# A change to a kernel

A Trainium2 kernel in raw Bass for eight cores. Each change is traced through the code before it is run; then its result is given, and at the end why.

## The inputs

From the reference program:

~~~python
D_MODEL = 1024
BATCH = 32
SEQ = 256
DEPTH = 2
DEC_BATCH = 4
DEC_SEQ = 1024
GRID_W = 64
W_MIX = D_MODEL
W_RET = 3 * D_MODEL // 8
H_RET = 6
DK_RET = W_RET // H_RET
DV_RET = W_RET // H_RET
W_SSD = 3 * D_MODEL // 8
P_SSD = 64
H_SSD = W_SSD // P_SSD
N_SSD = 128
G_SSD = 2
SSD_CONV = 4
CONV_CH = W_SSD + 2 * G_SSD * N_SSD
W_LRU = W_MIX - W_RET - W_SSD
LRU_BLOCKS = 4
LRU_BW = W_LRU // LRU_BLOCKS
LRU_CONV = 4
LRU_C = 8.0
D_FF = ((8 * D_MODEL // 3 + 127) // 128) * 128
FFN_CONV = 3
CHUNK = 64
ROPE_BASE = 10000.0
EPS = 1e-6
IN_DIM = 4 * W_RET + W_SSD + CONV_CH + H_SSD + 2 * W_LRU
F32 = jnp.float32
def setup_inputs(seed: int = 0) -> dict:
    key = jax.random.key(seed)
    ks = jax.random.split(key, 40)
    nrm = lambda k, shape, s: jax.random.normal(k, shape, F32) * s
    gain = lambda k, shape: 1.0 + nrm(k, shape, 0.02)
    g0 = 1.0 - 2.0 ** (-5.0 - jnp.arange(H_RET, dtype=F32))
    ret_base = jnp.log(g0) - jnp.log1p(-g0)
    dt0 = jnp.exp(jax.random.uniform(ks[16], (DEPTH, 2, H_SSD), F32, math.log(1e-3), math.log(1e-1)))
    u0 = jax.random.uniform(ks[26], (DEPTH, 2, W_LRU), F32, 0.9, 0.999)
    a0 = u0 ** (1.0 / LRU_C)
    return {
        "x_prompt": nrm(ks[0], (BATCH, SEQ, D_MODEL), 1.0),
        "x_sample": nrm(ks[1], (DEC_BATCH, DEC_SEQ, D_MODEL), 1.0),
        "c": nrm(ks[2], (DEC_BATCH, D_MODEL), 1.0),
        "c_ctx": nrm(ks[3], (D_MODEL,), 1.0),
        "state_ret": nrm(ks[4], (DEC_BATCH, DEPTH, 2, H_RET, DK_RET, DV_RET), 1.0),
        "state_ssd": nrm(ks[5], (DEC_BATCH, DEPTH, 2, H_SSD, N_SSD, P_SSD), 0.1),
        "state_lru": nrm(ks[6], (DEC_BATCH, DEPTH, 2, W_LRU), 0.5),
        "w_ada": nrm(ks[7], (DEPTH, D_MODEL, 6 * D_MODEL), 0.5 * D_MODEL ** -0.5),
        "b_ada": nrm(ks[8], (DEPTH, 6 * D_MODEL), 0.01),
        "norm1_g": gain(ks[9], (DEPTH, D_MODEL)),
        "norm2_g": gain(ks[10], (DEPTH, D_MODEL)),
        "w_in": nrm(ks[11], (DEPTH, D_MODEL, IN_DIM), D_MODEL ** -0.5),
        "ret_decay": ret_base + nrm(ks[12], (DEPTH, 2, H_RET), 0.1),
        "ret_norm_g": gain(ks[13], (DEPTH, W_RET)),
        "ssd_conv_w": nrm(ks[14], (DEPTH, SSD_CONV, CONV_CH), SSD_CONV ** -0.5),
        "ssd_conv_b": nrm(ks[15], (DEPTH, CONV_CH), 0.01),
        "ssd_dt_bias": dt0 + jnp.log(-jnp.expm1(-dt0)),
        "ssd_a_log": jnp.log(jax.random.uniform(ks[17], (DEPTH, 2, H_SSD), F32, 1.0, 16.0)),
        "ssd_d": gain(ks[18], (DEPTH, H_SSD)),
        "ssd_norm_g": gain(ks[19], (DEPTH, W_SSD)),
        "lru_conv_w": nrm(ks[20], (DEPTH, LRU_CONV, W_LRU), LRU_CONV ** -0.5),
        "lru_conv_b": nrm(ks[21], (DEPTH, W_LRU), 0.01),
        "lru_w_a": nrm(ks[22], (DEPTH, 2, LRU_BLOCKS, LRU_BW, LRU_BW), LRU_BW ** -0.5),
        "lru_b_a": nrm(ks[23], (DEPTH, 2, W_LRU), 0.01),
        "lru_w_x": nrm(ks[24], (DEPTH, 2, LRU_BLOCKS, LRU_BW, LRU_BW), LRU_BW ** -0.5),
        "lru_b_x": nrm(ks[25], (DEPTH, 2, W_LRU), 0.01),
        "lru_lambda": jnp.log(a0) - jnp.log1p(-a0),
        "w_out": nrm(ks[27], (DEPTH, W_MIX, D_MODEL), W_MIX ** -0.5),
        "ffn_w_up": nrm(ks[28], (DEPTH, D_MODEL, 2 * D_FF), D_MODEL ** -0.5),
        "ffn_conv_w": nrm(ks[29], (DEPTH, FFN_CONV, 2 * D_FF), FFN_CONV ** -0.5),
        "ffn_conv_b": nrm(ks[30], (DEPTH, 2 * D_FF), 0.01),
        "ffn_w_down": nrm(ks[31], (DEPTH, D_FF, D_MODEL), D_FF ** -0.5),
        "final_norm_g": gain(ks[32], (D_MODEL,)),
    }
~~~

## The kernel

This version passes the check below. Parts that the changes do not touch are left out, as marked.

~~~python
import numpy as np
from contextlib import ExitStack
import concourse.bass as bass
import concourse.mybir as mybir
from concourse.bass_utils import run_bass_kernel_spmd
F32 = mybir.dt.float32
BF16 = mybir.dt.bfloat16
AF = mybir.ActivationFunctionType
ALU = mybir.AluOpType
AX = mybir.AxisListType
D = 1024
L = 2
NSEG = 6
SEGT = 256
T = NSEG * SEGT
# ... lines 16 to 20 left out
W_LRU = 256
# ... lines 22 to 27 stand in the diff
PK_FCW, PK_FCB, PK_RDEC, PK_DTB, PK_ALOG, PK_SSDD = 128, 260, 304, 322, 334, 346
NPK = 352
CT_P, CT_N, CT_I, CT_E, NCT = 0, 384, 768, 1280, 1284
def piece_list():
    pl = []
    for i in range(12):
        pl.append((("ada", i), "w_ada", i * 512, 512, D))
    for pi, nm in enumerate(("q", "k", "v", "g")):
# ... lines 36 to 41 left out
    for fc in range(8):
# ... lines 43 to 47 left out
    for fc in range(8):
# ... lines 49 to 52 left out
    for (name, srcn, col0, ncols, K) in piece_list():
# ... lines 54 to 65 left out
    def tick(self, name, *key, by=1):
        sem = self.sem(name)
        self.count[name] += by
        assert (name, key) not in self.value, (name, key)
        self.value[name, key] = self.count[name]
        return sem, by
# ... lines 72 to 74 left out
    def at(self, name, *key):
        return self.sem(name), (self.known[name, key] if self.known else 1)
# ... lines 77 to 79 left out
    def wait_ge(self, sem, value):
        if value > self.met.get(id(sem), 0):
            self.met[id(sem)] = value
            self.e.wait_ge(sem, value)
class Arena:
    def __init__(self, nc, base=16512, limit=229344):
        self.nc, self.base, self.top, self.limit, self.n, self.peak = nc, base, base, limit, 0, base
    def alloc(self, name, shape, dt):
        nbytes = int(np.prod(shape[1:])) * (4 if dt == F32 else 2)
        off = (self.top + 31) // 32 * 32
        assert off + nbytes <= self.limit, f"SBUF overflow allocating {name}: {off + nbytes}"
        self.top = off + nbytes
        self.peak = max(self.peak, self.top)
        self.n += 1
        return self.nc.alloc_sbuf_tensor_at(f"{name}_{self.n}", list(shape), dt, offset=off)
    def mark(self):
        return self.top
    def release(self, m):
        self.top = m
def bc(ap, shape):
    return ap.to_broadcast(list(shape))
class Obj:
    pass
def emit(known):
    nc = bass.Bass("TRN2", target_bir_lowering=False)
    din = lambda name, shape: nc.dram_tensor(name, list(shape), F32, kind="ExternalInput").ap()
    dout = lambda name, shape: nc.dram_tensor(name, list(shape), F32, kind="ExternalOutput").ap()
    xT_d = din("xT", [D, T])
# ... lines 108 to 117 left out
    ctab_d = din("ctab", [128, NCT])
    POFF, WTOT = piece_offsets()
    wpk_d = din("wpk", [L, 128, WTOT])
# ... lines 121 to 124 left out
    with ExitStack() as st:
        M = Marks(nc, st, known)
        at, tick = M.at, M.tick
        AR = Arena(nc)
        pd = [st.enter_context(nc.psum_tensor(f"psd{i}", [128, 1024], F32)) for i in range(4)]
        ps = [pd[i // 2][:, (i % 2) * 512:(i % 2 + 1) * 512] for i in range(8)]
        xT = AR.alloc("xT", [128, 8, T], F32)
# ... lines 132 to 144 stand in the diff
        rmask = AR.alloc("rmask", [128, 6, 384], F32)
# ... lines 146 to 151 left out
        epsT = AR.alloc("epsT", [128, 1], F32)
        quarter = AR.alloc("quarter", [128, 1], F32)
# ... lines 154 to 159 stand in the diff
        top = AR.mark()
# ... lines 161 to 163 left out
        def layout(nseg):
# ... lines 165 to 190 left out
            proj = AR.mark()
# ... lines 192 to 227 left out
            proj = AR.mark()
# ... lines 229 to 242 left out
            AR.release(top)
            Z.Sbf = AR.alloc("Sbfs", [128, nch, 2, 384], BF16)
            B.ssd = Z
# ... lines 246 to 281 stand in the diff
        def stage_end(q, e, me, *k):
            if me != "sp":
                e.drain().then_inc(*tick(f"end_{me}", *k))
            for other in ("pe", "act", "dve", "pool"):
                if other != me:
                    q.wait_ge(*at(f"end_{other}", *k))
            for o in OUTS if k[-1] in ("retscan", "ssdscan", "lru") else ():
                if me == "sp":
                    M.note(o, "end", *k)
                q.wait_ge(*at(o, "end", *k))
# ... lines 292 to 296 left out
        def sp_ret(q, e, l, g, R, seg0, nseg):
            ntok = nseg * SEGT
            if g == 0:
                for d in range(2):
                    e.dma_start(out=R.S0[:, d, :], in_=s0ret_d[l, d]).then_inc(*tick("ld_s0", l, g, "ret", d, by=16))
                for i in range(2):
                    e.dma_start(out=R.rope[i][:], in_=rope_d[i, seg0 * SEGT:seg0 * SEGT + ntok, :].rearrange("(c p) f -> p c f", p=128)).then_inc(*tick("ld_rope", l, i, by=16))
            for n in range(nseg):
                q.wait_ge(*(at("dve_rS", l, n) if g == 0 else at("act_kv", l, g, n)))
                for d in range(2):
                    s = n if d == 0 or g == 1 else nseg - 1 - n
# ... lines 308 to 330 stand in the diff
                sp_ret(q, e, l, g, B.ret, seg0, nseg)
                stage_end(q, e, "sp", l, g, "retscan")
                q.wait_ge(*at("dve_lst", l, g))
                e.dma_start(out=olru_d[l, :, seg0:seg0 + nseg, :], in_=B.lru.lst[:]).then_inc(*tick("out_lru", l, g, by=16))
                stage_end(q, e, "sp", l, g, "lru")
                for d in range(2):
                    e.dma_start(out=B.ssd.S0[:, d, :], in_=s0ssd_d[l, d]).then_inc(*tick("ld_s0", l, g, "ssd", d, by=16))
                stage_end(q, e, "sp", l, g, "ssdproj")
                for n in range(1, nch, 2):
                    q.wait_ge(*at("dve_S", l, g, n, "new"))
                    for d in range(2):
# ... lines 342 to 348 stand in the diff
                    q.wait_ge(*at("dve_yo", tb, kc))
                    e.dma_start(out=yT_d[kc * 128:(kc + 1) * 128, tb * 512:(tb + 1) * 512], in_=yo[:, kc % 2, :]).then_inc(*tick(f"yout{kc % 2}", tb, kc, by=16))
            q.wait_ge(*at("yout0", 2, 6))
# ... lines 352 to 358 stand in the diff
                for kc in range(8):
                    q.wait_ge(*at("act_sq", *k, tb, kc))
                    if kc == 0 and tb > 0:
                        q.wait_ge(*at("act_rstd", *k, tb - 1))
                    ins = e.matmul(out=ps[1][:, :], lhsT=onesb[:], rhs=sq[:, kc, :], start=(kc == 0), stop=(kc == 7))
                    ins.then_inc(*tick("pe_sumsq", *k, tb, kc))
        def pe_ret(q, e, l, g, R, hT, nseg):
# ... lines 366 to 375 left out
            for pi, nm in enumerate(("q", "k", "v")):
                wv, wi = pe_piece(q, l, g, (nm,))
                for c in range(nch):
# ... lines 379 to 382 left out
                    for kc in range(8):
                        ins = e.matmul(out=ps[i % 5][:, 0:384], lhsT=chunk(hT, kc, c), rhs=wv[:, kc, :], start=(kc == 0), stop=(kc == 7))
                    ins.then_inc(*tick("pe_rp", *K, i))
# ... lines 386 to 392 stand in the diff
                kv = pd[n % 2]
# ... lines 394 to 396 left out
                for fc in range(3):
                    f = slice(fc * 128, (fc + 1) * 128)
                    for jb in range(2):
# ... lines 400 to 405 stand in the diff
                    q.wait_ge(*at("act_rg", *K, i - 3))
                for kc in range(8):
                    ins = e.matmul(out=ps[4 + i % 3].rearrange("p (a b) -> p a b", a=2), lhsT=wv[:, kc, fc * 128:(fc + 1) * 128], rhs=hT[:, kc, 2 * tb:2 * tb + 2, 1:257], start=(kc == 0), stop=(kc == 7))
# ... lines 409 to 421 left out
            def variance(y):
# ... lines 423 to 425 left out
                e.matmul(out=ps[5], lhsT=blk64[:], rhs=R.sq[y % 2][:], start=True, stop=True).then_inc(*tick("pe_rvar", *K, y))
            scores(0)
            for x in range(12 * ntb):
                tb, fc, s2, hp = x // 12, x // 4 % 3, x // 2 % 2, x % 2
                y, s = x // 4, 2 * tb + s2
# ... lines 431 to 436 stand in the diff
                for jb in range(2):
# ... lines 438 to 448 left out
        def pe_lru(q, e, l, g, U, hT, nseg):
            ntb = nseg // 2
            K = (l, g)
            wv, wi = pe_piece(q, l, g, ("lru",))
# ... lines 453 to 479 left out
        def pe_ssdproj(q, e, l, g, Z, hT, nseg):
            nch, ntb = nseg * 2, nseg // 2
            K = (l, g)
            wv, wi = pe_piece(q, l, g, ("dt",))
# ... lines 484 to 488 left out
            wv, wi = pe_piece(q, l, g, ("z",))
# ... lines 490 to 512 left out
            for x in range(7 * ntb):
                fc, p = divmod(x, ntb)
                if fc % 4 == 0 and p == 0:
                    wv, wi = pe_piece(q, l, g, ("xbc", fc // 4))
# ... lines 517 to 530 left out
        def pe_ssdscan(q, e, l, g, Z, nch):
# ... lines 532 to 562 left out
            for c in range(nch):
# ... lines 564 to 576 left out
                for h in range(6):
# ... lines 578 to 580 left out
                    ins = e.matmul(out=ps[3 + c % 2][:, oc], lhsT=ssdDI[:, h, :], rhs=Z.XS[:, c, oc], start=False, stop=True)
                ins.then_inc(*tick("pe_so", *K, c))
# ... lines 583 to 588 stand in the diff
            q.wait_ge(*at("ld_pool", "onesb"))
# ... lines 590 to 604 stand in the diff
                pe_ret(q, e, l, g, B.ret, hT, nseg)
                stage_end(q, e, "pe", l, g, "retscan")
                pe_lru(q, e, l, g, B.lru, hT, nseg)
                stage_end(q, e, "pe", l, g, "lru")
# ... lines 609 to 612 left out
                for fc in range(8):
                    wv, wi = pe_piece(q, l, g, ("out", fc))
                    for tb in range(ntb):
                        i = fc * ntb + tb
                        if i >= 5:
                            q.wait_ge(*at("dve_res1", l, g, i - 5))
# ... lines 619 to 627 stand in the diff
                    for j in range(4 if pi < 5 else 2):
                        for p in range(ntb):
                            for vg, (wv, wi) in enumerate(wvs):
# ... lines 631 to 639 left out
                for fc in range(8):
                    wv, wi = pe_piece(q, l, g, ("dn", fc))
# ... lines 642 to 655 left out
        def act_norm(q, e, k, bufs3, ntb, seg0, hT, Ax, sh0):
            sq, rstd, tmpx = bufs3 if len(bufs3) == 3 else (*bufs3, None)
            for tb in range(ntb):
                t0 = (seg0 + 2 * tb) * SEGT
                for kc in range(8):
                    if tb > 0:
                        q.wait_ge(*at("pe_sumsq", *k, tb - 1, kc))
                    e.activation(out=sq[:, kc, :], in_=xT[:, kc, t0:t0 + 512], func=AF.Square).then_inc(*tick("act_sq", *k, tb, kc))
                q.wait_ge(*at("pe_sumsq", *k, tb, 7))
                if tb > 0:
                    q.wait_ge(*at("dve_tmpx" if hT is not None else "dve_yo", *((*k, tb - 1, 7) if hT is not None else (tb - 1, 7))))
                e.activation(out=rstd[:], in_=ps[1][:, :], func=AF.Ln, scale=1.0 / D, bias=epsT[:]).then_inc(*tick("act_lnms", *k, tb))
                q.wait_ge(*at("act_lnms", *k, tb))
# ... lines 669 to 675 stand in the diff
            if l > 0:
# ... lines 677 to 680 left out
            q.wait_ge(*at("ld_tab", l))
# ... lines 682 to 684 left out
            e.activation(out=rcd[:].rearrange("p a b -> p (a b)"), in_=retla[:, l, 12:18], func=AF.Exp, scale=256.0).then_inc(*tick("act_tab", l, "dec"))
            q.wait_ge(*at("dve_tab", l, 5))
# ... lines 687 to 818 left out
        def act_ssdscan(q, e, l, g, Z, nch, seg0):
# ... lines 820 to 842 left out
            for c in range(nch):
# ... lines 844 to 859 left out
                e.activation(out=Z.un[c % 2][:], in_=u, func=AF.Copy, scale=Z.ss[:, 0:1]).then_inc(*tick("act_un", *K, c))
            out(nch - 1)
        def act_program(e):
            q = Lane(e)
            q.wait_ge(*at("ld_c", "cT", 7))
            e.activation(out=scT[:], in_=cTf[:], func=AF.Silu).then_inc(*tick("act_scT"))
            e.activation(out=tmp12[:], in_=pk[:, :, PK_RDEC:PK_RDEC + 18], func=AF.Exp, scale=-1.0).then_inc(*tick("act_set", 0))
            q.wait_ge(*at("act_set", 0))
            e.activation(out=tmp12[:], in_=tmp12[:], func=AF.Ln, bias=1.0).then_inc(*tick("act_set", "ret"))
            e.activation(out=ssdA[:], in_=pk[:, :, PK_ALOG:PK_ALOG + 12], func=AF.Exp).then_inc(*tick("act_set", "ssd"))
            e.activation(out=tmp4[:], in_=pk[:, :, PK_LLAM:PK_LLAM + 4], func=AF.Exp, scale=-1.0).then_inc(*tick("act_set", 1))
# ... lines 871 to 885 stand in the diff
                stage_end(q, e, "act", l, g, "retscan")
                act_lru(q, e, l, g, B.lru, nseg)
                stage_end(q, e, "act", l, g, "lru")
                act_ssdproj(q, e, l, g, B.ssd, nseg)
# ... lines 890 to 897 stand in the diff
                        for vg in range(2):
# ... lines 899 to 904 left out
                            e.activation(out=ua[:], in_=pair(pd[u % 3])[:, :, 1:257], func=AF.Identity, scale=pk[:, l, wc:wc + 1], bias=pk[:, l, wb:wb + 1]).then_inc(*tick("act_utap", l, g, u))
# ... lines 906 to 910 left out
        def dve_norm(q, e, k, bufs3, ntb, seg0):
            for tb in range(ntb):
                t0 = (seg0 + 2 * tb) * SEGT
                q.wait_ge(*at("act_rstd", *k, tb))
# ... lines 915 to 925 stand in the diff
                q.wait_ge(*at("dve_tab", l, "p", h))
                e.scalar_tensor_tensor(out=rmask[:, h, :], in0=bufs[0].ctab[:, CT_N:CT_N + 384], scalar=retla[:, l, 6 + h:7 + h], in1=rmask[:, h, :], op0=ALU.mult, op1=ALU.add).then_inc(*tick("dve_tab", l, h))
# ... lines 928 to 940 stand in the diff
# ... lines 941 to 1008 left out
            for x in range(12 * ntb):
# ... lines 1010 to 1013 left out
                e.tensor_tensor(out=R.A[x % 3][:], in0=ps[x % 3].rearrange("p (a b) -> p a b", a=2), in1=bass.AP(rmask, h * 384 + 128, [[6 * 384, 128], [-128, 2], [1, 256]]), op=ALU.mult).then_inc(*tick("dve_rA", *K, x))
# ... lines 1015 to 1020 stand in the diff
            e.tensor_tensor(out=h[:, :, 1:nseg, 0], in0=h[:, :, 0:nseg - 1, 256], in1=bc(lk8, [128, 8, nseg - 1]), op=ALU.mult)
            for r in range(right):
                ins = e.tensor_tensor(out=h[:, :, 0:nseg - 1, 257 + r], in0=h[:, :, 1:nseg, 1 + r], in1=bc(lk8, [128, 8, nseg - 1]), op=ALU.mult)
# ... lines 1024 to 1102 left out
        def dve_ssdscan(q, e, l, g, Z, seg0, nseg):
# ... lines 1104 to 1136 left out
            for c in range(nch):
# ... lines 1138 to 1144 left out
                e.tensor_tensor(out=t[:, 0, :], in0=ps[3 + c % 2][:, 0:384], in1=t[:, 0, :], op=ALU.add).then_inc(*tick("dve_st", *K, c, 1))
                q.wait_ge(*at("dve_st", *K, c, 1))
                e.tensor_tensor(out=t[:, 0, :], in0=t[:, 0, :], in1=t[:, 1, :], op=ALU.add).then_inc(*tick("dve_st", *K, c, 2))
# ... lines 1148 to 1151 left out
        def dve_residual(q, e, l, g, seg0, ntb, prod, done, bank, col0):
            for fc in range(8):
                for tb in range(ntb):
# ... lines 1155 to 1161 stand in the diff
            e.memset(ap=blk64[0:64, 0:64], constant=1.0 / 64)
# ... lines 1163 to 1170 left out
            q.wait_ge(*at("act_set", "lru"))
# ... lines 1172 to 1193 stand in the diff
                dve_norm(q, e, (l, g, 1), B.n1, ntb, seg0)
                dve_halo(q, e, B.hT, l, g, seg0, nseg, 2, "dve_halo1", at("act_h", l, g, 1, ntb - 1, 7))
# ... lines 1196 to 1199 left out
                stage_end(q, e, "dve", l, g, "lru")
                dve_ssdproj(q, e, l, g, B.ssd, seg0, nseg)
                stage_end(q, e, "dve", l, g, "ssdproj")
# ... lines 1203 to 1209 stand in the diff
                dve_halo(q, e, B.h2T, l, g, seg0, nseg, 1, "dve_halo2", at("act_h", l, g, 2, ntb - 1, 7))
# ... lines 1211 to 1214 left out
                for fc in range(22):
                    for p in range(ntb):
                        i = fc * ntb + p
                        for vg in range(2):
# ... lines 1219 to 1224 left out
                            e.scalar_tensor_tensor(out=ua[:], in0=u3[:, :, 2:258], scalar=pk[:, l, wc + 2:wc + 3], in1=ua[:], op0=ALU.mult, op1=ALU.add).then_inc(*tick("dve_up", l, g, u))
# ... lines 1226 to 1230 left out
            rstd = fin[1]
            for tb in range(3):
                q.wait_ge(*at("act_rstd", "f", 0, 0, tb))
                for kc in range(8):
# ... lines 1235 to 1240 stand in the diff
            e.memset(ap=R.KTp[:], constant=0.0)
            e.memset(ap=R.Vp[:], constant=0.0)
# ... lines 1243 to 1249 stand in the diff
                if c >= 4:
                    q.wait_ge(*at("pe_rkv", *K, c // 2 - 2))
# ... lines 1252 to 1257 stand in the diff
                for s in range(nseg):
                    if s >= 2:
                        q.wait_ge(*at("pe_rin", l, 12 * ((s - 2) // 2) + 4 * 2 + 2 * (s % 2) + 1))
# ... lines 1261 to 1266 stand in the diff
            q.wait_ge(*at("dve_dte", *K))
# ... lines 1268 to 1285 left out
        def pool_program(e):
            q = Lane(e)
            for l in range(L):
                for j in range(8):
                    e.dma_start(out=lruw[:, l * 8 + j, :], in_=lruw_d[l, j]).then_inc(*tick("ld_pool", "lruw", l, j, by=16))
            e.dma_start(out=identb[:], in_=cmat_d[5]).then_inc(*tick("ld_pool", "identb", by=16))
            e.dma_start(out=onesb[:], in_=cmat_d[4]).then_inc(*tick("ld_pool", "onesb", by=16))
            load_upto(q, e, 0, 0, ("ada", 2))
            stage_end(q, e, "pool", "setup")
# ... lines 1295 to 1304 stand in the diff
                load_upto(q, e, l, g, ("z",))
                stage_end(q, e, "pool", l, g, "lru")
                load_upto(q, e, l, g, ("out", 1))
                stage_end(q, e, "pool", l, g, "ssdproj")
# ... lines 1309 to 1319 stand in the diff
            block.scalar(act_program)
# ... lines 1321 to 1369 left out
def prep_inputs(inp):
# ... lines 1371 to 1374 left out
    for l in range(L):
        for (name, srcn, col0, ncols, K) in piece_list():
            o, nk, _ = offs[name]
# ... lines 1378 to 1380 left out
    pk = np.zeros((L, 128, NPK), np.float32)
# ... lines 1382 to 1389 left out
        for fc in range(7):
# ... lines 1391 to 1393 left out
        for fc in range(2):
# ... lines 1395 to 1401 left out
        for fc in range(44):
# ... lines 1403 to 1469 left out
    B, SQ = 32, 256
# ... lines 1471 to 1489 left out
~~~

## The check

Each version is built for the chip and then run in the instruction-level simulator with its race detector on. The run must end, and the outputs must be finite and agree with the reference within bounds. A version can fail by a data race, a semaphore race, a deadlock, NaN or inf, wrong values, a read of memory that it has not written, or a refusal by the build. The simulator fills memory that was never written with NaN and refuses most reads of bytes that still belong to an earlier tile.

## Change 1, to the kernel above

~~~diff
--- before.py
+++ after.py
@@ -22,6 +22,7 @@
 D_FF = 2816
 IN_DIM = 3334
 EPS = 1e-6
+EXTRA = 204768
 GROUPS = ((0, 4), (4, 2))
 PK_N1, PK_N2, PK_BADA, PK_RNG, PK_SNG = 0, 8, 16, 64, 67
 PK_SCW, PK_SCB, PK_LCW, PK_LCB, PK_LBA, PK_LBX, PK_LLAM = 70, 98, 105, 113, 115, 119, 123
@@ -132,13 +133,13 @@
         pk = AR.alloc("pk", [128, L, NPK], F32)
         pkf = AR.alloc("pkf", [128, 8], F32)
         flags = AR.alloc("flags", [128, 32], F32)
-        cmat = AR.alloc("cmat", [128, 6, 128], F32)
+        cmat = AR.alloc("cmat", [128, 5, 128], F32)
         identb = AR.alloc("identb", [128, 128], BF16)
         onesb = AR.alloc("onesb", [128, 128], BF16)
         scT = AR.alloc("scT", [128, 8, 2], BF16)
-        modT = AR.alloc("modT", [128, 48, 2], F32)
-        A1 = AR.alloc("A1", [128, 8, 2], F32)
-        A2 = AR.alloc("A2", [128, 8, 2], F32)
+        modT = AR.alloc("modT", [128, L, 48, 2], F32)
+        A1 = AR.alloc("A1", [128, L, 8, 2], F32)
+        A2 = AR.alloc("A2", [128, L, 8, 2], F32)
         lruw = AR.alloc("lruw", [128, L * 8, 128], BF16)
         ssdDI = AR.alloc("ssdDI", [128, 6, 128], BF16)
         retla = AR.alloc("retla", [128, L, 18], F32)
@@ -154,6 +155,10 @@
         lruh = AR.alloc("lruh", [128, L, 12], F32)
         NSLOT = 3
         wbuf = [AR.alloc(f"wbuf{i}", [128, 4096], BF16) for i in range(NSLOT)]
+        here = AR.mark()
+        AR.release(EXTRA)
+        wbuf += [AR.alloc(f"wbuf{NSLOT + i}", [128, 4096], BF16) for i in range(3)]
+        AR.release(here)
         TRI = [cmat[:, 0, :], cmat[:, 1, :]]
         STRICT = [cmat[:, 2, :], cmat[:, 3, :]]
         ONESF = cmat[:, 4, :]
@@ -246,36 +251,57 @@
             AR.release(top)
             B.h2T = AR.alloc("h2T", [128, 8, nseg, 258], BF16)
             B.actT = AR.alloc("actT", [128, 22, ntok], BF16)
-            B.n2 = (AR.alloc("sq", [128, 8, 512], BF16), AR.alloc("rstd", [128, 512], F32), AR.alloc("tmpx", [128, 4, 512], F32))
+            proj = AR.mark()
+            B.n2 = (AR.alloc("sq", [128, 8, 512], BF16), AR.alloc("rstd2", [128, nseg // 2, 512], F32), AR.alloc("tmpx", [128, 4, 512], F32))
+            AR.release(proj)
             B.uacc = [AR.alloc(f"uacc{i}", [128, 2, 256], F32) for i in range(8)]
             return B
         bufs = [layout(nseg) for (_, nseg) in GROUPS]
         AR.release(top)
         fin = (AR.alloc("sq", [128, 8, 512], BF16), AR.alloc("rstd", [128, 512], F32))
         yo = AR.alloc("yo", [128, 2, 512], F32)
-        order = []
+        ADA = {(0, 0): dict(q=(4,), k=(5,), v=(6, 7), s=(8, 9, 10, 11)), (0, 1): dict(q=(0,), k=(1,), v=(2, 3), s=(4, 5)),
+               (1, 0): dict(q=(6,), k=(7,), v=(8, 9), s=(10, 11)), (1, 1): dict(q=(), k=(), v=(), s=())}
+        order = [(0, 0, ("ada", i)) for i in range(4)]
         for l in range(L):
-            order += [(l, 0, ("ada", i)) for i in range(12)]
             for g in range(2):
-                order += [(l, g, (n,)) for n in ("q", "k", "v", "g", "lru", "dt", "z")]
+                la = 1 if (l, g) == (0, 1) else l
+                for n in ("q", "k", "v", "g"):
+                    order += [(l, g, (n,))] + [(la, 0, ("ada", i)) for i in ADA[l, g].get(n, ())]
+                order += [(la, 0, ("ada", i)) for i in ADA[l, g]["s"]]
+                order += [(l, g, (n,)) for n in ("lru", "dt", "z")]
                 order += [(l, g, ("xbc", 0)), (l, g, ("xbc", 1))]
                 order += [(l, g, ("out", fc)) for fc in range(8)]
                 for pi in range(6):
                     order += [(l, g, ("upv", pi)), (l, g, ("upg", pi))]
                 order += [(l, g, ("dn", fc)) for fc in range(8)]
         place = {k: i for i, k in enumerate(order)}
+        slot_of, before = [], []
+        free = {s: -1 for s in range(6)}
+        for i, (l, g, name) in enumerate(order):
+            wide = place[l, 0, ("out", 2)] <= i < (place[1, 0, ("q",)] if l == 0 else len(order))
+            s = min((s for s in free if wide or s < NSLOT), key=lambda s: free[s])
+            slot_of.append(s)
+            before.append(free[s])
+            free[s] = i
         USER = dict(ada="pe_ada", q="pe_rp", k="pe_rp", v="pe_rp", g="pe_rp", z="pe_sz", dt="pe_sdt", xbc="pe_sx",
                     lru="pe_lg", out="pe_out", upv="pe_up", upg="pe_up", dn="pe_dn")
         def wview(i):
             _, nk, ncols = POFF[order[i][2]]
-            return bass.AP(wbuf[i % NSLOT], 0, [[4096, 128], [ncols, nk], [1, ncols]])
+            return bass.AP(wbuf[slot_of[i]], 0, [[4096, 128], [ncols, nk], [1, ncols]])
         def load_upto(q, e, l, g, name):
             for i in range(load_upto.n, place[l, g, name] + 1):
-                if i >= NSLOT:
-                    q.wait_ge(*at(USER[order[i - NSLOT][2][0]], "piece", i - NSLOT))
                 pl, _, pname = order[i]
+                s, j = slot_of[i], before[i]
+                if j >= 0:
+                    q.wait_ge(*at(USER[order[j][2][0]], "piece", j))
+                if s >= NSLOT and (j < 0 or j < place[pl, 0, ("out", 0)]):
+                    for other in ("pe", "act", "dve"):
+                        q.wait_ge(*at(f"end_{other}", pl, 0, "ssdscan"))
+                    for o in OUTS:
+                        q.wait_ge(*at(o, "end", pl, 0, "ssdscan"))
                 off, nk, ncols = POFF[pname]
-                e.dma_start(out=wbuf[i % NSLOT][:, 0:nk * ncols], in_=wpk_d[pl][:, off:off + nk * ncols]).then_inc(*tick(f"w{i % NSLOT}", i, by=16))
+                e.dma_start(out=wbuf[s][:, 0:nk * ncols], in_=wpk_d[pl][:, off:off + nk * ncols]).then_inc(*tick(f"w{s}", i, by=16))
             load_upto.n = max(load_upto.n, place[l, g, name] + 1)
         load_upto.n = 0
         OUTS = ["out_S0", "out_S1", "out_S2", "out_lru", "out_ret"]
@@ -308,23 +334,24 @@
                     e.dma_start(out=oret_d[seg0 + s, l, d], in_=R.KVs[:, s, d, :]).then_inc(*tick("out_ret", l, g, n, d, by=16))
         def sp_program(e):
             q = Lane(e)
-            for kc in range(8):
-                e.dma_start(out=xT[:, kc, :], in_=xT_d[kc * 128:(kc + 1) * 128, :]).then_inc(*tick("ld_x", kc, by=16))
             for l in range(L):
                 e.dma_start(out=pk[:, l, :], in_=pk_d[l]).then_inc(*tick("ld_c", "pk", l, by=16))
                 e.dma_start(out=s0lru[:, l, :], in_=s0lru_d[l]).then_inc(*tick("ld_c", "s0", l, by=16))
             e.dma_start(out=pkf[:], in_=pkf_d).then_inc(*tick("ld_c", "pkf", by=16))
             e.dma_start(out=flags[:], in_=flags_d).then_inc(*tick("ld_c", "flags", by=16))
-            for j in range(6):
+            for j in range(5):
                 e.dma_start(out=cmat[:, j, :], in_=cmat_d[j]).then_inc(*tick("ld_c", "cmat", j, by=16))
             for kc in range(8):
                 e.dma_start(out=cTf[:, kc, :], in_=cT_d[kc * 128:(kc + 1) * 128, :]).then_inc(*tick("ld_c", "cT", kc, by=16))
+            e.dma_start(out=bufs[0].ctab[:], in_=ctab_d).then_inc(*tick("ld_tab", 0, by=16))
+            for g, ts_ in ((0, slice(0, 1024)), (1, slice(1024, 1536))):
+                for kc in range(8):
+                    e.dma_start(out=xT[:, kc, ts_], in_=xT_d[kc * 128:(kc + 1) * 128, ts_]).then_inc(*tick(f"ld_x{g}", kc, by=16))
             stage_end(q, e, "sp", "setup")
-            q.wait_ge(*at("ld_x", 7))
             for l, g, seg0, nseg in both:
                 B, nch = bufs[g], nseg * 2
                 gt0, ntok = seg0 * SEGT, nseg * SEGT
-                if g == 0:
+                if g == 0 and l > 0:
                     e.dma_start(out=B.ctab[:], in_=ctab_d).then_inc(*tick("ld_tab", l, by=16))
                 stage_end(q, e, "sp", l, g, "start")
                 stage_end(q, e, "sp", l, g, "norm1")
@@ -342,7 +369,6 @@
                         c = n if d == 0 else nch - 1 - n
                         e.dma_start(out=ossd_d[seg0 + c // 2, l, d], in_=B.ssd.S[(n + 1) % 3][:, d, :]).then_inc(*tick(f"out_S{(n + 1) % 3}", l, g, n, d, by=16))
                 stage_end(q, e, "sp", l, g, "ssdscan")
-                stage_end(q, e, "sp", l, g, "outproj")
                 stage_end(q, e, "sp", l, g, "ffn")
             for tb in range(3):
                 for kc in range(8):
@@ -352,7 +378,7 @@
             q.wait_ge(*at("yout1", 2, 7))
         def pe_piece(q, l, g, name):
             i = place[l, g, name]
-            q.wait_ge(*at(f"w{i % NSLOT}", i))
+            q.wait_ge(*at(f"w{slot_of[i]}", i))
             return wview(i), i
         def pe_norm(q, e, k, sq, ntb):
             for tb in range(ntb):
@@ -386,7 +412,8 @@
                     if 2 <= i < 2 * nch + 2:
                         turn(i - 2)
                 M.note("pe_rp", "piece", wi)
-            wv, wi = pe_piece(q, l, g, ("g",))
+                for piece in ADA[l, g][nm] if nm != "v" else ():
+                    pe_ada(q, e, 1 if (l, g) == (0, 1) else l, piece)
             q.wait_ge(*at("dve_vc", *K, nch - 1))
             q.wait_ge(*at("act_rT", *K, 2 * nch - 1))
             for n in range(nseg):
@@ -400,6 +427,9 @@
                         c = 2 * n + jb
                         ins = e.matmul(out=kv[:, fc * 256:(fc + 1) * 256], lhsT=R.Ktok[:, c, f], rhs=R.Vs[:, c % 4, :, f], start=(jb == 0), stop=(jb == 1))
                 ins.then_inc(*tick("pe_rkv", *K, n))
+            for piece in ADA[l, g]["v"]:
+                pe_ada(q, e, 1 if (l, g) == (0, 1) else l, piece)
+            wv, wi = pe_piece(q, l, g, ("g",))
             for i in range(3 * ntb):
                 fc, tb = divmod(i, ntb)
                 if i >= 3:
@@ -431,6 +461,9 @@
                 oc = ps[3 + y % 2][:, s2 * 256:(s2 + 1) * 256]
                 if x + 1 < 12 * ntb:
                     scores(x + 1)
+                late = ADA[l, g]["s"]
+                if x % 5 == 4 and x // 5 < len(late):
+                    pe_ada(q, e, 1 if (l, g) == (0, 1) else l, late[x // 5])
                 q.wait_ge(*at("dve_rA", *K, x))
                 if x % 4 == 0 and y >= 2:
                     q.wait_ge(*at("dve_ryt", *K, y - 2))
@@ -583,6 +616,16 @@
                 if c > 0:
                     turn(c - 1)
             turn(nch - 1)
+        def pe_ada(q, e, l, piece):
+            wv, wi = pe_piece(q, l, 0, ("ada", piece))
+            for j4 in range(4):
+                fc = piece * 4 + j4
+                for kc in range(8):
+                    ins = e.matmul(out=ps[7][:, fc * 2:fc * 2 + 2], lhsT=wv[:, kc, j4 * 128:(j4 + 1) * 128], rhs=scT[:, kc, :], start=(kc == 0), stop=(kc == 7))
+            ins.then_inc(*tick("pe_ada", "piece", wi))
+        def pe_square(q, e, l, g, i, ntb, sq):
+            q.wait_ge(*at("act_sq2", l, g, i))
+            e.matmul(out=ps[6 + i % ntb], lhsT=onesb[:], rhs=sq[:, i % 8, :], start=(i // ntb == 0), stop=(i // ntb == 7)).then_inc(*tick("pe_sumsq2", l, g, i))
         def pe_program(e):
             q = Lane(e)
             stage_end(q, e, "pe", "setup")
@@ -590,15 +633,10 @@
             for l, g, seg0, nseg in both:
                 B, nch, ntb = bufs[g], nseg * 2, nseg // 2
                 hT = B.hT
-                if g == 0:
+                if l == 0 and g == 0:
                     q.wait_ge(*at("act_scT"))
-                    for piece in range(12):
-                        wv, wi = pe_piece(q, l, 0, ("ada", piece))
-                        for j4 in range(4):
-                            fc = piece * 4 + j4
-                            for kc in range(8):
-                                ins = e.matmul(out=ps[0][:, fc * 2:fc * 2 + 2], lhsT=wv[:, kc, j4 * 128:(j4 + 1) * 128], rhs=scT[:, kc, :], start=(kc == 0), stop=(kc == 7))
-                        ins.then_inc(*tick("pe_ada", "piece", wi))
+                    for piece in range(4):
+                        pe_ada(q, e, 0, piece)
                 stage_end(q, e, "pe", l, g, "start")
                 pe_norm(q, e, (l, g, 1), B.n1[0], ntb)
                 stage_end(q, e, "pe", l, g, "norm1")
@@ -619,9 +657,11 @@
                         for kc in range(8):
                             ins = e.matmul(out=ps[1 + i % 5][:, :], lhsT=wv[:, kc, :], rhs=B.ycT[:, kc, tb * 512:(tb + 1) * 512], start=(kc == 0), stop=(kc == 7))
                         ins.then_inc(*tick("pe_out", l, g, i))
+                        if i >= 3:
+                            pe_square(q, e, l, g, i - 3, ntb, B.n2[0])
                     M.note("pe_out", "piece", wi)
-                stage_end(q, e, "pe", l, g, "outproj")
-                pe_norm(q, e, (l, g, 2), B.n2[0], ntb)
+                for i in range(8 * ntb - 3, 8 * ntb):
+                    pe_square(q, e, l, g, i, ntb, B.n2[0])
                 q.wait_ge(*at("dve_halo2", l, g))
                 for pi in range(6):
                     wvs = [pe_piece(q, l, g, (nm, pi)) for nm in ("upv", "upg")]
@@ -669,7 +709,26 @@
                 e.activation(out=rstd[:], in_=rstd[:], func=AF.Exp, scale=-0.5).then_inc(*tick("act_rstd", *k, tb))
                 for kc in range(8 if hT is not None else 0):
                     q.wait_ge(*at("dve_tmpx", *k, tb, kc))
-                    e.activation(out=hT(kc, tb), in_=tmpx[:, kc % 4, :].rearrange("p (a b) -> p a b", a=2), func=AF.Identity, scale=Ax[:, kc, k[1]:k[1] + 1], bias=modT[:, sh0 + kc, k[1]:k[1] + 1]).then_inc(*tick("act_h", *k, tb, kc))
+                    e.activation(out=hT(kc, tb), in_=tmpx[:, kc % 4, :].rearrange("p (a b) -> p a b", a=2), func=AF.Identity, scale=Ax[:, k[0], kc, k[1]:k[1] + 1], bias=modT[:, k[0], sh0 + kc, k[1]:k[1] + 1]).then_inc(*tick("act_h", *k, tb, kc))
+        def act_norm2(q, e, l, g, B, ntb, seg0):
+            sq, rstd, tmpx = B.n2
+            for i in range(8 * ntb):
+                fc, tb = divmod(i, ntb)
+                t0 = (seg0 + 2 * tb) * SEGT
+                q.wait_ge(*at("dve_res1", l, g, i))
+                if i >= 8:
+                    q.wait_ge(*at("pe_sumsq2", l, g, i - 8))
+                e.activation(out=sq[:, i % 8, :], in_=xT[:, fc, t0:t0 + 512], func=AF.Square).then_inc(*tick("act_sq2", l, g, i))
+            for tb in range(ntb):
+                q.wait_ge(*at("pe_sumsq2", l, g, 7 * ntb + tb))
+                e.activation(out=rstd[:, tb, :], in_=ps[6 + tb], func=AF.Ln, scale=1.0 / D, bias=epsT[:]).then_inc(*tick("act_lnms", l, g, 2, tb))
+            for tb in range(ntb):
+                q.wait_ge(*at("act_lnms", l, g, 2, tb))
+                e.activation(out=rstd[:, tb, :], in_=rstd[:, tb, :], func=AF.Exp, scale=-0.5).then_inc(*tick("act_rstd", l, g, 2, tb))
+            for tb in range(ntb):
+                for kc in range(8):
+                    q.wait_ge(*at("dve_tmpx", l, g, 2, tb, kc))
+                    e.activation(out=B.h2T[:, kc, 2 * tb:2 * tb + 2, 1:257], in_=tmpx[:, kc % 4, :].rearrange("p (a b) -> p a b", a=2), func=AF.Identity, scale=A2[:, l, kc, g:g + 1], bias=modT[:, l, 24 + kc, g:g + 1]).then_inc(*tick("act_h", l, g, 2, tb, kc))
         def B_ycT(g):
             return bufs[g].ycT
         def act_tables(q, e, l):
@@ -871,15 +930,15 @@
             q.wait_ge(*at("act_set", 1))
             e.activation(out=tmp4[:], in_=tmp4[:], func=AF.Ln, bias=1.0).then_inc(*tick("act_set", "lru"))
             stage_end(q, e, "act", "setup")
-            q.wait_ge(*at("ld_x", 7))
             q.wait_ge(*at("dve_eps"))
             for l, g, seg0, nseg in both:
                 B, nch, ntb, ntok = bufs[g], nseg * 2, nseg // 2, nseg * SEGT
                 if g == 0:
                     act_tables(q, e, l)
                 stage_end(q, e, "act", l, g, "start")
+                q.wait_ge(*at(f"ld_x{g}", 7))
                 if g == 0:
-                    q.wait_ge(*at("dve_mod", l))
+                    q.wait_ge(*at("dve_mod", l, 8))
                 act_norm(q, e, (l, g, 1), B.n1, ntb, seg0, lambda kc, tb: B.hT[:, kc, 2 * tb:2 * tb + 2, 1:257], A1, 0)
                 stage_end(q, e, "act", l, g, "norm1")
                 act_ret(q, e, l, g, B.ret, nseg)
@@ -890,8 +949,7 @@
                 stage_end(q, e, "act", l, g, "ssdproj")
                 act_ssdscan(q, e, l, g, B.ssd, nch, seg0)
                 stage_end(q, e, "act", l, g, "ssdscan")
-                stage_end(q, e, "act", l, g, "outproj")
-                act_norm(q, e, (l, g, 2), B.n2, ntb, seg0, lambda kc, tb: B.h2T[:, kc, 2 * tb:2 * tb + 2, 1:257], A2, 24)
+                act_norm2(q, e, l, g, B, ntb, seg0)
                 for fc in range(22):
                     for p in range(ntb):
                         i = fc * ntb + p
@@ -915,11 +973,22 @@
                 for kc in range(8):
                     if kc >= 4 or tb > 0:
                         q.wait_ge(*at("act_h", *k, *((tb, kc - 4) if kc >= 4 else (tb - 1, kc + 4))))
-                    e.tensor_tensor(out=bufs3[2][:, kc % 4, :], in0=xT[:, kc, t0:t0 + 512], in1=bufs3[1][:], op=ALU.mult).then_inc(*tick("dve_tmpx", *k, tb, kc))
+                    e.tensor_tensor(out=bufs3[2][:, kc % 4, :], in0=xT[:, kc, t0:t0 + 512], in1=bufs3[1][:] if k[2] == 1 else bufs3[1][:, tb, :], op=ALU.mult).then_inc(*tick("dve_tmpx", *k, tb, kc))
+        def dve_mod(q, e, l, p0, p1):
+            c = slice(p0 * 4, p1 * 4)
+            q.wait_ge(*at("pe_ada", "piece", place[l, 0, ("ada", p1 - 1)]))
+            e.tensor_tensor(out=modT[:, l, c, :], in0=ps[7][:, p0 * 8:p1 * 8].rearrange("p (a b) -> p a b", b=2), in1=bc(pk[:, l, PK_BADA + p0 * 4:PK_BADA + p1 * 4].unsqueeze(2), [128, (p1 - p0) * 4, 2]), op=ALU.add).then_inc(*tick("dve_ada", l, p0))
+            q.wait_ge(*at("dve_ada", l, p0))
+            for Ax, sc0, ng in ((A1, 8, PK_N1), (A2, 32, PK_N2)):
+                if p0 * 4 < sc0 + 8 <= p1 * 4:
+                    e.tensor_scalar(out=Ax[:, l], in0=modT[:, l, sc0:sc0 + 8, :], scalar1=1.0, scalar2=None, op0=ALU.add).then_inc(*tick("dve_ada", l, "s", sc0))
+                    q.wait_ge(*at("dve_ada", l, "s", sc0))
+                    e.tensor_tensor(out=Ax[:, l], in0=Ax[:, l], in1=bc(pk[:, l, ng:ng + 8].unsqueeze(2), [128, 8, 2]), op=ALU.mult).then_inc(*tick("dve_mod", l, sc0))
         def dve_tables(q, e, l):
             if l > 0:
                 q.wait_ge(*at("pool_Vs", l - 1, 1, 3))
             q.wait_ge(*at("dve_setup"))
+            q.wait_ge(*at("ld_pool", "onesb"))
             q.wait_ge(*at("ld_tab", l))
             for h in range(6):
                 e.tensor_scalar(out=rmask[:, h, :], in0=bufs[0].ctab[:, CT_P:CT_P + 384], scalar1=retla[:, l, h:h + 1], scalar2=None, op0=ALU.mult).then_inc(*tick("dve_tab", l, "p", h))
@@ -928,13 +997,13 @@
             if l > 0:
                 q.wait_ge(*at("pe_so", l - 1, 1, 3))
             for h in range(6):
-                e.tensor_scalar(out=ssdDI[:, h, :], in0=cmat[:, 5, :], scalar1=pk[:, l, PK_SSDD + h:PK_SSDD + h + 1], scalar2=None, op0=ALU.mult)
+                e.tensor_scalar(out=ssdDI[:, h, :], in0=identb[:], scalar1=pk[:, l, PK_SSDD + h:PK_SSDD + h + 1], scalar2=None, op0=ALU.mult)
             for d in range(2):
                 for jb in range(2):
                     ins = e.tensor_scalar(out=rend[:, d, jb, :], in0=retla[:, l, d * 6:(d + 1) * 6], scalar1=bufs[0].ctab[:, CT_E + d * 2 + jb:CT_E + d * 2 + jb + 1], scalar2=None, op0=ALU.mult)
             ins.then_inc(*tick("dve_tab", l, "end"))
             q.wait_ge(*at("act_tab", l, "mask"))
-            e.tensor_tensor(out=rmask[:, :, 128:256], in0=rmask[:, :, 128:256], in1=bc(cmat[:, 5, :].unsqueeze(1), [128, 6, 128]), op=ALU.add).then_inc(*tick("dve_tab", l, "mask"))
+            e.tensor_tensor(out=rmask[:, :, 128:256], in0=rmask[:, :, 128:256], in1=bc(identb[:].unsqueeze(1), [128, 6, 128]), op=ALU.add).then_inc(*tick("dve_tab", l, "mask"))
         def dve_ret(q, e, l, g, B, seg0, nseg):
             R = B.ret
             nch, ntb = nseg * 2, nseg // 2
@@ -1015,6 +1084,12 @@
                 if x % 4 == 3 and x > 3:
                     normed(x // 4 - 1)
             normed(3 * ntb - 1)
+            if (l, g) == (0, 0):
+                dve_mod(q, e, 0, 4, 12)
+            elif (l, g) == (0, 1):
+                dve_mod(q, e, 1, 0, 6)
+            elif (l, g) == (1, 0):
+                dve_mod(q, e, 1, 6, 12)
         def dve_halo(q, e, h, l, g, seg0, nseg, right, name, done):
             lk8 = flags[:, seg0 + 1:seg0 + nseg].unsqueeze(1)
             q.wait_ge(*done)
@@ -1155,7 +1230,7 @@
                     i = fc * ntb + tb
                     q.wait_ge(*at(prod, l, g, i))
                     ts_ = slice((seg0 + 2 * tb) * SEGT, (seg0 + 2 * tb + 2) * SEGT)
-                    e.scalar_tensor_tensor(out=xT[:, fc, ts_], in0=bank(i)[:, :], scalar=modT[:, col0 + fc, g:g + 1], in1=xT[:, fc, ts_], op0=ALU.mult, op1=ALU.add).then_inc(*tick(done, l, g, i))
+                    e.scalar_tensor_tensor(out=xT[:, fc, ts_], in0=bank(i)[:, :], scalar=modT[:, l, col0 + fc, g:g + 1], in1=xT[:, fc, ts_], op0=ALU.mult, op1=ALU.add).then_inc(*tick(done, l, g, i))
         def dve_program(e):
             q = Lane(e)
             e.memset(ap=epsT[:], constant=EPS)
@@ -1172,22 +1247,13 @@
             e.tensor_scalar_mul(out=lruh[:, :, 8:12], in0=tmp4[:], scalar1=-4.0)
             e.tensor_scalar_mul(out=lruh[:, :, 0:8], in0=pk[:, :, PK_LBA:PK_LBA + 8], scalar1=0.5).then_inc(*tick("dve_setup"))
             stage_end(q, e, "dve", "setup")
-            q.wait_ge(*at("ld_x", 7))
             q.wait_ge(*at("ld_c", "cT", 7))
             for l, g, seg0, nseg in both:
                 B, nch, ntb, ntok = bufs[g], nseg * 2, nseg // 2, nseg * SEGT
                 if g == 0:
                     dve_tables(q, e, l)
-                    q.wait_ge(*at("pe_ada", "piece", place[l, 0, ("ada", 11)]))
-                    psv = ps[0][:, 0:96].rearrange("p (a b) -> p a b", a=48)
-                    e.tensor_tensor(out=modT[:], in0=psv, in1=bc(pk[:, l, PK_BADA:PK_BADA + 48].unsqueeze(2), [128, 48, 2]), op=ALU.add).then_inc(*tick("dve_ada", l, 0))
-                    q.wait_ge(*at("dve_ada", l, 0))
-                    for Ax, sc0 in ((A1, 8), (A2, 32)):
-                        e.tensor_scalar(out=Ax[:], in0=modT[:, sc0:sc0 + 8, :], scalar1=1.0, scalar2=None, op0=ALU.add).then_inc(*tick("dve_ada", l, sc0))
-                    q.wait_ge(*at("dve_ada", l, 32))
-                    for Ax, ng in ((A1, PK_N1), (A2, PK_N2)):
-                        ins = e.tensor_tensor(out=Ax[:], in0=Ax[:], in1=bc(pk[:, l, ng:ng + 8].unsqueeze(2), [128, 8, 2]), op=ALU.mult)
-                    ins.then_inc(*tick("dve_mod", l))
+                if l == 0 and g == 0:
+                    dve_mod(q, e, 0, 0, 4)
                 stage_end(q, e, "dve", l, g, "start")
                 for edge, s in ((0, 0), (257, nseg - 1), (258, nseg - 1)):
                     e.memset(ap=B.hT[:, :, s, edge:edge + 1], constant=0.0)
@@ -1203,7 +1269,6 @@
                 dve_ssdscan(q, e, l, g, B.ssd, seg0, nseg)
                 stage_end(q, e, "dve", l, g, "ssdscan")
                 dve_residual(q, e, l, g, seg0, ntb, "pe_out", "dve_res1", lambda i: ps[1 + i % 5], 16)
-                stage_end(q, e, "dve", l, g, "outproj")
                 for edge in (0, 257):
                     e.memset(ap=B.h2T[:, :, 0 if edge == 0 else nseg - 1, edge:edge + 1], constant=0.0)
                 dve_norm(q, e, (l, g, 2), B.n2, ntb, seg0)
@@ -1235,6 +1300,9 @@
                     if kc >= 2 or tb > 0:
                         q.wait_ge(*at(f"yout{kc % 2}", *((tb, kc - 2) if kc >= 2 else (tb - 1, kc + 6))))
                     e.scalar_tensor_tensor(out=yo[:, kc % 2, :], in0=xT[:, kc, tb * 512:(tb + 1) * 512], scalar=pkf[:, kc:kc + 1], in1=rstd[:], op0=ALU.mult, op1=ALU.mult).then_inc(*tick("dve_yo", tb, kc))
+        def load_late(q, e, l, g, n):
+            for i in ADA[l, g]["s"][0:n]:
+                load_upto(q, e, 1 if (l, g) == (0, 1) else l, 0, ("ada", i))
         def pool_ret(q, e, l, g, R, nseg):
             nch = nseg * 2
             K = (l, g)
@@ -1243,7 +1311,7 @@
             if g == 0:
                 e.memset(ap=R.Sbf[:], constant=0.0)
             e.drain().then_inc(*tick("pool_zero", *K))
-            load_upto(q, e, l, g, ("lru",))
+            load_upto(q, e, l, g, ("v",))
             q.wait_ge(*at("act_tab", l, "end"))
             for c in range(nch):
                 q.wait_ge(*at("act_rp", *K, 2 * nch + c))
@@ -1252,6 +1320,7 @@
                 for d in range(2):
                     ins = e.tensor_tensor(out=R.Vs[:, c % 4, d, :].rearrange("p (a b) -> p a b", a=6), in0=R.Vtok[:, c, :].rearrange("p (a b) -> p a b", a=6), in1=bc(rend[:, d, c % 2, :].unsqueeze(2), [128, 6, 64]), op=ALU.mult)
                 ins.then_inc(*tick("pool_Vs", *K, c))
+            load_upto(q, e, l, g, ("g",))
             if g == 0:
                 q.wait_ge(*at("act_rT", *K, 2 * nch - 1))
                 q.wait_ge(*at("act_tab", l, "dec"))
@@ -1261,6 +1330,9 @@
                     for d in range(2):
                         ins = e.tensor_tensor(out=R.Qs[s % 2][:, d, :, :], in0=R.QT[:, :, s * 256:(s + 1) * 256], in1=rdec[:, d, :, :], op=ALU.mult)
                     ins.then_inc(*tick("pool_Qs", l, s))
+                    if s == 1:
+                        load_late(q, e, l, g, 2)
+            load_late(q, e, l, g, 4)
         def pool_ssdscan(q, e, l, g, Z, nch):
             K = (l, g)
             six = lambda a: a.rearrange("p (a b) -> p a b", a=6)
@@ -1295,10 +1367,8 @@
             q.wait_ge(*at("ld_c", "cT", 7))
             for l, g, seg0, nseg in both:
                 B, nch = bufs[g], nseg * 2
-                if g == 0:
-                    load_upto(q, e, l, g, ("ada", 11))
+                load_upto(q, e, l, g, ("k",))
                 stage_end(q, e, "pool", l, g, "start")
-                load_upto(q, e, l, g, ("v",))
                 stage_end(q, e, "pool", l, g, "norm1")
                 pool_ret(q, e, l, g, B.ret, nseg)
                 stage_end(q, e, "pool", l, g, "retscan")
@@ -1309,11 +1379,7 @@
                 pool_ssdscan(q, e, l, g, B.ssd, nch)
                 stage_end(q, e, "pool", l, g, "ssdscan")
                 load_upto(q, e, l, g, ("out", 7))
-                stage_end(q, e, "pool", l, g, "outproj")
-                load_upto(q, e, l, g, ("upg", 0))
                 load_upto(q, e, l, g, ("dn", 7))
-                if l + 1 < L and g == 1:
-                    load_upto(q, e, l + 1, 0, ("ada", 1))
                 stage_end(q, e, "pool", l, g, "ffn")
         with nc.Block() as block:
             block.tensor(pe_program)
~~~

### Trace

1. The hunks in order.
- `EXTRA = 204768`. `cmat` drops to 5 matrices. `modT`, `A1`, `A2` gain an `L` axis. Three more `wbuf` are placed at `EXTRA`.
- `n2` now overlays `uacc`. `order` is rebuilt from `ADA`. `slot_of` and `before` replace `i % NSLOT`, and `load_upto` gains waits.
- `sp_program` moves `ctab` to setup and splits `ld_x` into `ld_x0` and `ld_x1`. The "outproj" barrier goes.
- `pe_ada` writes bank 7. `pe_square` writes `ps[6 + i % ntb]`. `act_norm2`, `dve_mod` and `load_late` are new. `identb` replaces `cmat[:, 5]`.
- `pool_ret` and `pool_program` load in smaller portions.

2. Space. The extra slots run from 204768 for 3 × 8192 = 24576 bytes and end at 229344, which equals `limit`, so the assert `off + nbytes <= self.limit` holds (204768 is a multiple of 32). Whether every layout live with them stays below 204768 depends on allocations left out. For g = 0, `h2T` (16512), `actT` (45056) and `n2` (8192 + 4096 + 8192) take 82048 bytes above `top`. The exact `top` cannot be formed.

3. `n2` over `uacc`: can `act_utap` overwrite `sq`, `rstd2` or `tmpx` too early? The first up matmul waits `dve_halo2`, which waits `act_h` of the last tile. That follows every `dve_tmpx`, and those follow `act_rstd` and the last `pe_sumsq2`. Every reader has finished, so this closes.

4. The removed "outproj" barrier ordered residuals before norm 2. Now `act_norm2` waits `dve_res1` per tile, `pe_square` waits `act_sq2`, and `sq` reuse at i >= 8 waits `pe_sumsq2` i - 8. The `h2T` memsets come after `dve_residual`, which has waited for all of `pe_out`, so no `ycT` read is still open. Where `ycT` lies relative to `sq` is left out. Up matmuls into banks 0 to 5 wait `dve_halo2`, behind every residual read. Banks 6 and 7 each hold one accumulation group, so the Trainium skill's warning about a second `first_mm` clearing an open group in a bank does not bite.

5. Bank 7 for `pe_ada`. `dve_mod(0, 0, 4)` precedes the "start" barrier, and the next write comes after it. `dve_mod(0, 4, 12)` waits for piece 11. Each group of eight matmuls closes before the next opens. The printed retention matmuls use banks 0 to 6; `turn` is left out.

6. `ssdDI` and `rmask` now read `identb` after `ld_pool` "onesb". The count covers `identb` too, because ticks are cumulative and onesb is the last of them. A bf16 SBUF input is a legal VectorE operand.

7. `order` in numbers. (0,0): ada0-3 are 0-3, q 4, ada4 5, k 6, ada5 7, v 8, ada6-7 9-10, g 11, ada8-11 12-15, lru 16, dt 17, z 18, xbc 19-20, out 21-28, up 29-40, dn 41-48. (0,1): q 49, ada0 50, k 51, ada1 52, v 53, ada2 54, ada3 55, g 56, ada4-5 57-58, lru 59, and so on to dn7 at 91. (1,0): q 92, with out0 at 107.

8. Can the (0,0) loads block? Up to 22 the slot is i % 3 and j = i - 3. "k" (6) needs ada3 used, which PE does before "start". "v" (8) needs q and ada4, which PE consumes in turn. "g" (11) needs k, ada5 and v, loaded after the `Vs` loop; PE's kv matmuls do not need g. Pieces 12 and 13 are loaded at s = 1 and need ada6 and ada7, which PE runs before g. At s = 2 Pool waits `pe_rin` x = 9. PE needs ada8 at x = 4 and ada9 at x = 9, both loaded. Then 14 needs g and 15 needs ada8. No cycle.

9. Wide slots. `wide` for l = 0 covers 23 <= i < 92. At 23 the slots 3, 4, 5 hold -1 and are taken by 23, 24, 25; then slot 2 (last used at 20), 0 and 1. Least recent use then repeats 3, 4, 5, 2, 0, 1 by (i - 23) % 6. Loads 23 to 25 wait `end_*` of (0, 0, "ssdscan"), which has happened by then: Pool loads them after its own stage end. Later, j >= 23 >= place[0,0,out0] = 21, so pieces with `pl` = 0 add no wait.

10. Do the layer-1 ada pieces in this window behave the same? They carry `la = 1`, so `pl, _, pname = order[i]` gives pl = 1. Piece 50 has (50-23) % 6 = 3, slot 2: no extra wait. Piece 52 has remainder 5, slot 1: none. Piece 54 (ada2) has 31 % 6 = 1, slot 4, with j = 48. The test `s >= NSLOT and (j < 0 or j < place[pl, 0, ("out", 0)])` is 48 < 107, true. Pool therefore issues `q.wait_ge(*at(f"end_{other}", pl, 0, "ssdscan"))` with pl = 1, meaning layer 1's SSD scan.

11. Who is stuck? Piece 54 is loaded in `pool_ret` for (0,1) by `load_upto(q, e, l, g, ("g",))`. PE in (0,1) runs `for piece in ADA[l, g]["v"]: pe_ada(...)`, whose `pe_piece` waits `w4` for piece 54. PE cannot pass it, so it never reaches (0, 1, "retscan"), still less the drain that increments `end_pe` for (1, 0, "ssdscan"). ACT and DVE halt at waits that need PE. Pool waits for PE and PE waits for Pool. `end_pe` is a cumulative count, and its marked value for (1,0) cannot be met by earlier ticks. No other engine loads weights, so nothing breaks the ring.

12. Ranking. The hang is certain on every schedule, in layer 0 group 1. Places with unseen lines (`turn`'s banks, the size below `EXTRA`, `ycT` against `sq`) would act earlier if faulty, but no printed line shows a fault there. The forecast is a deadlock between Pool's load of piece 54 and PE's use of it.

Verdict before the run: it deadlocks (chance of passing: 3 in 100).

### Result

The version passed the check.

## Why change 1 passed

A near version deadlocked:

~~~text
DeadlockException: Deadlock detected!
simulate(): machine quiescent with 5 timeline(s) still parked — deadlock:
  Core 0: PL waits for PE, PE waits for PL.
  Core 0: PL is stuck at I-19208 (EventSemaphore, just before kernel.py:304): pe_ada (Sem107) is 0 and must be >= 1. PE I-325 (Matmult, kernel.py:622) would add 1, but comes 35 instructions after I-290, where PE is stuck; 23 more instructions would add to it.
  Core 0: PE is stuck at I-290 (EventSemaphore): end_pool (Sem103) is 0 and must be >= 1. PL I-19210 (Drain, just after kernel.py:304) would add 1, but comes 2 instructions after I-19208, where PL is stuck; 28 more instructions would add to it.
[cut]
~~~

From that version to this one:

~~~diff
--- before.py
+++ after.py
@@ -413,7 +413,6 @@
                         turn(i - 2)
                 M.note("pe_rp", "piece", wi)
-                for piece in ADA[l, g][nm]:
+                for piece in ADA[l, g][nm] if nm != "v" else ():
                     pe_ada(q, e, 1 if (l, g) == (0, 1) else l, piece)
-            wv, wi = pe_piece(q, l, g, ("g",))
             q.wait_ge(*at("dve_vc", *K, nch - 1))
             q.wait_ge(*at("act_rT", *K, 2 * nch - 1))
@@ -429,4 +428,7 @@
                         ins = e.matmul(out=kv[:, fc * 256:(fc + 1) * 256], lhsT=R.Ktok[:, c, f], rhs=R.Vs[:, c % 4, :, f], start=(jb == 0), stop=(jb == 1))
                 ins.then_inc(*tick("pe_rkv", *K, n))
+            for piece in ADA[l, g]["v"]:
+                pe_ada(q, e, 1 if (l, g) == (0, 1) else l, piece)
+            wv, wi = pe_piece(q, l, g, ("g",))
             for i in range(3 * ntb):
                 fc, tb = divmod(i, ntb)
@@ -1361,11 +1363,11 @@
             e.dma_start(out=identb[:], in_=cmat_d[5]).then_inc(*tick("ld_pool", "identb", by=16))
             e.dma_start(out=onesb[:], in_=cmat_d[4]).then_inc(*tick("ld_pool", "onesb", by=16))
-            load_upto(q, e, 0, 0, ("ada", 3))
+            load_upto(q, e, 0, 0, ("ada", 2))
             stage_end(q, e, "pool", "setup")
             q.wait_ge(*at("ld_c", "cT", 7))
             for l, g, seg0, nseg in both:
                 B, nch = bufs[g], nseg * 2
+                load_upto(q, e, l, g, ("k",))
                 stage_end(q, e, "pool", l, g, "start")
-                load_upto(q, e, l, g, ("k",))
                 stage_end(q, e, "pool", l, g, "norm1")
                 pool_ret(q, e, l, g, B.ret, nseg)
~~~

The place where the near version broke is setup, where Pool loads weights while PE stands at a barrier. With three narrow slots, pieces 0 to 2 load freely. Piece 3 reuses slot 0 and must first wait for `pe_ada` of piece 0. PE runs that only after `stage_end(q, e, "pe", "setup")`.

The near version called `load_upto(q, e, 0, 0, ("ada", 3))` before Pool's own setup end. Its message shows the ring: Pool at I-19208 needs `pe_ada` >= 1, which PE I-325 would add 35 instructions past I-290. PE at I-290 needs `end_pool`, which Pool's drain I-19210 would add two instructions later.

The passing version stops at `("ada", 2)`. Piece 3 must still arrive before "start", because PE runs `for piece in range(4)` ahead of that barrier, so `load_upto(q, e, l, g, ("k",))` now precedes Pool's "start". For (0,0), loads 3 to 6 wait for ada 0 to 3, all used before "start".

The first two hunks cut a second ring, which the near run did not reach. There PE in (0,0) would wait for piece 9 (ada6) ahead of its kv matmuls, while Pool loads piece 9 only after its `Vs` loop, which from c = 4 waits for `pe_rkv`.

The layer-1 ada pieces in (0,1) stay in slots 0 to 2, since `wide` uses each entry's own `l`. Piece 54 waits only for piece 50, which PE runs after q. The deciding rule comes from the code and the message: a load placed before a barrier may wait only for work ahead of that barrier.

On a chip. No chip run of this version is shown, and a pass in the simulator leaves that open.

The trace in hindsight. Step 9 went wrong with "`wide` for l = 0 covers 23 <= i < 92", applied to every entry. In `for i, (l, g, name) in enumerate(order)` the `l` is the entry's own, and `order` stores the ada pieces of (0,1) with `la` = 1. For them the test is `place[1, 0, ("out", 2)] <= i`, that is 109 <= i, which is false, so only slots 0 to 2 qualify.

Recounted, piece 50 takes slot 2, 51 slot 0, 52 slot 1, 53 slot 3, and 54 slot 2 with `before` 50. Step 10's slot 4 and j = 48 are false; g, piece 56, takes that slot. With `s >= NSLOT` false, the extra wait is never issued and step 11's ring does not exist. Step 9's cycle by `(i - 23) % 6` therefore breaks at piece 54, and step 12's certain hang falls with the ring. Step 10 itself read pl = 1 from the same tuple.

Step 8 reached the right closure for the "k" load, but never tested Pool's setup load against PE's setup barrier, where the near version failed.

To carry over. When a change assigns weight slots from a prefetch list, evaluate the slot test with each entry's own fields. For each load placed before a barrier, check that the use which frees its slot lies ahead of that barrier on the consuming engine.
